# A change to a kernel

A Trainium2 kernel in raw Bass. Each change is traced through the code before it is run; then its result is given, and at the end why.

## The inputs

From the reference program:

~~~python
D_MODEL = 1024
BATCH = 1
SEQ = 512
DEPTH = 2
EPS = 1e-6
HEAD_DIM = 64
Q_BLOCK = 128
LRU_WIDTH = 512
LRU_BLOCKS = 8
LRU_BLOCK = LRU_WIDTH // LRU_BLOCKS
CONV_WIDTH = 4
LRU_C = 8.0
NSA_HEADS = 8
NSA_KV_GROUPS = 2
NSA_HPG = NSA_HEADS // NSA_KV_GROUPS
CMP_LEN = 32
CMP_STRIDE = 16
CMP_HIDDEN = 128
SLC_LEN = 64
SLC_TOPN = 8
WIN = 512
FORCE_SCORE = 1e4
DSA_HEADS = 16
DSA_KV_HEADS = 2
DSA_HPG = DSA_HEADS // DSA_KV_HEADS
IDX_HEADS = 8
IDX_DIM = 64
IDX_TOPK_MAX = 256
D_FF = -(-8 * D_MODEL // (3 * 256)) * 256
NSA_Q = NSA_HEADS * HEAD_DIM
NSA_KV = NSA_KV_GROUPS * HEAD_DIM
IN0_SIZES = (LRU_WIDTH, LRU_WIDTH, NSA_Q, NSA_KV, NSA_KV, NSA_KV, NSA_KV, NSA_KV, NSA_KV, NSA_HEADS * 3)
IN0 = sum(IN0_SIZES)
MIX0 = LRU_WIDTH + NSA_Q
IN1_SIZES = (DSA_HEADS * HEAD_DIM, DSA_KV_HEADS * HEAD_DIM, DSA_KV_HEADS * HEAD_DIM, IDX_HEADS * IDX_DIM, IDX_DIM, IDX_HEADS)
IN1 = sum(IN1_SIZES)
MIX1 = DSA_HEADS * HEAD_DIM
A_WIDTH = D_MODEL // 2
CHUNK = 128
BLOCK = 128
def setup_inputs(seed=0):
    out = dict(first_inputs(seed))
    for name, value in second_inputs(seed + 1).items():
        if name != "x":
            out[name + "_2"] = value
    return out
def setup_inputs(seed=0):
    import zlib
    import numpy as np
    out = dict(_drawn_inputs(seed))
    spreads = {}
    factors = {'l0_norm_mix': 3.32,
     'l0_norm_ffn': 2.95,
     'l0_mod_b': 2.993,
     'l0_conv_b': 4.936,
     'l0_lru_ba': 8.0,
     'l0_lru_bx': 8.0,
     'l0_cmp_pe_k': 7.447,
     'l0_cmp_w1_k': 2.783,
     'l0_cmp_w2_k': 2.684,
     'l1_norm_mix': 3.877,
     'l1_norm_ffn': 2.92,
     'l1_mod_b': 4.042,
     'even_norm_g_2': 3.423,
     'even_b_in_2': 3.221,
     'even_v_ln_g_2': 8.0,
     'even_v_ln_b_2': 8.0,
     'even_b_s_2': 6.364,
     'even_conv_b_2': 3.26,
     'even_conv_ln_g_2': 16.002,
     'even_conv_ln_b_2': 16.433,
     'odd_norm_g_2': 8.0,
     'ffn_norm_g_2': 3.054,
     'ffn_conv_b_2': 3.133,
     'final_norm_g_2': 8.092}
    for name, (base, spread) in spreads.items():
        noise = np.random.default_rng([zlib.crc32(name.encode()), seed]).standard_normal(out[name].shape)
        drawn = base * np.exp(spread * noise) if base else spread * noise
        out[name] = jnp.asarray(drawn.astype(out[name].dtype))
    for name, factor in factors.items():
        out[name] = (out[name] * factor).astype(out[name].dtype)
    return out
~~~

## The kernel

This version passes the check below. Parts that the changes do not touch are left out, as marked.

~~~python
from contextlib import ExitStack
import numpy as np
import concourse.bass as bass
from concourse import mybir
F32 = mybir.dt.float32
F32R = mybir.dt.float32r
ALU = mybir.AluOpType
ACT = mybir.ActivationFunctionType
AX_X = mybir.AxisListType.X
P = 128
D = 1024
T = 512
KB = D // P
QB = T // P
HD = 64
# ... lines 16 to 23 left out
LC = LRU // P
CMP_LEN, CMP_STRIDE, NCMP = 32, 16, (T - 32) // 16 + 1
# ... lines 26 to 35 left out
P_KC, P_VC = 0, 1
P_AX = 2
P_Q0 = P_AX + LC
# ... lines 39 to 94 left out
def build(nc, A):
    with ExitStack() as ctx:
        base = (nc.sbuf_base + 63) // 64 * 64
        place = [base]
        def sb(name, shape, dt=F32, at=None):
            size = int(np.prod(shape[1:])) * 4
            where = place[0] if at is None else at
            if at is None:
                place[0] += (size + 63) // 64 * 64
            return nc.alloc_sbuf_tensor_at(name, list(shape), dt, offset=where)
        def sem(name):
            return ctx.enter_context(nc.semaphore(name))
        bank = [ctx.enter_context(nc.psum_tensor(f"bank{n}", [P, 512], F32)) for n in range(8)]
# ... lines 108 to 110 left out
        x = sb("x", [P, KB, T])
        hx = place[0]
        h_hi = sb("h_hi", [P, KB, T], F32R)
        h_lo = sb("h_lo", [P, KB, T], F32R)
        raw = sb("raw", [P, RING, KB * P])
        mx = place[0] + 2 * RING * KB * P * 4
        w_hi = sb("w_hi", [P, RING, KB * P], F32R)
        w_lo = sb("w_lo", [P, RING, KB * P], F32R)
        assert place[0] == mx
        modraw = sb("modraw", [P, 2, KB * P])
        modsum = sb("modsum", [P, SUMS, P])
        cols = sb("cols", [P, N_COLS])
        ident = sb("ident", [P, P])
        ones = sb("ones", [P, P])
        modv = sb("modv", [P, 2 * MOD])
        gains = sb("gains", [P, 4 * KB])
        plain = sb("plain", [P, 2])
        csil = sb("csil", [P, KB])
        root = sb("root", [P, 6 * QB])
# ... lines 130 to 136 stand in the diff
        wg_hi = sb("wg_hi", [P, KB, 24], F32R)
        wg_lo = sb("wg_lo", [P, KB, 24], F32R)
        gT = sb("gT", [P, T])
        cst = sb("cst", [P, 4, QB, 8])
        vdiag = sb("vdiag", [P, 4, HD])
        small = sb("small", [P, QB, 24])
        gx = place[0]
        g_hi = sb("g_hi", [P, KB, T], F32R)
        g_lo = sb("g_lo", [P, KB, T], F32R)
# ... lines 146 to 150 left out
        def g(name, shape, kib, dt=F32):
            return sb(name, shape, dt, at=gx + int(kib * 1024))
        def v(name, shape, kib):
            return sb(name, shape, at=vx + int(kib * 1024))
        def s(name, shape, kib):
            return sb(name, shape, at=sx + int(kib * 1024))
        first_mods = [sb(f"first_mods{n}", [P, 4, KB * P], at=at)
# ... lines 158 to 170 left out
        orow2 = v("orow2", [P, QB, D], 16)
        prob = s("prob", [P, 4, T], 8)
        probT = s("probT", [P, 4, T], 16)
# ... lines 174 to 183 stand in the diff
        hid = v("hid", [P, 2, 64], 18.75)
        hidT = v("hidT", [P, P], 19.5)
        kdiag = v("kdiag", [P, 64], 19.25)
        vtok0 = v("vtok0", [P, QB, 256], 20)
        lruw = s("lruw", [P, 2, LC, HD], 0)
# ... lines 189 to 192 left out
        sp = sb("sp", [P, 6, LC])
# ... lines 194 to 198 left out
        k1 = sb("k1", [P, T], at=mx)
# ... lines 200 to 212 left out
        diag16 = sb("diag16", [P, 16, P], at=mask_at)
# ... lines 214 to 218 left out
        q3 = sb("q3", [P, KB, T], at=hx)
        k3 = sb("k3", [P, KB, T], at=hx + 16 * 1024)
# ... lines 221 to 226 left out
        first_landed = [sem(f"first_landed{n}") for n in range(BATCHES)]
        first_added = sem("first_added")
        consts_landed = sem("consts_landed")
# ... lines 230 to 235 stand in the diff
        small_landed = sem("small_landed")
        filled = sem("filled")
        hi_ready = sem("hi_ready")
        lo_ready = sem("lo_ready")
        panel_done = sem("panel_done")
        bank_free = sem("bank_free")
# ... lines 242 to 288 left out
        hid_ready = sem("hid_ready")
# ... lines 290 to 408 left out
        OT_WIDE = [2, 4, 4]
# ... lines 410 to 427 left out
        def _(sp_):
# ... lines 429 to 433 left out
            def load_pair(m, after):
                sp_.wait_ge(mod_summed, after)
                sp_.dma_start(modraw[:, :, :], A["pairs"][m]).then_inc(mod_landed, 16)
            def load_first(n):
                sp_.dma_start(first_mods[n][:, :, :], A["first"][n]).then_inc(first_landed[n], 16)
            sp_.dma_start(cols[:, :], A["cols"]).then_inc(consts_landed, 16)
            sp_.dma_start(x[:, :, :], A["x"]).then_inc(x_landed, 16)
# ... lines 441 to 446 left out
            sp_.dma_start(modraw[:, :, :], A["pairs"][0]).then_inc(mod_landed, 16)
# ... lines 448 to 489 left out
        def _(pe):
# ... lines 491 to 512 left out
            def by_k(p, m_hi, m_lo, ready, ks):
                for k in ks:
                    pe.wait_ge(h_lo_ready, ready + k + 1)
                    for slot in range(p % RING, p % RING + 3):
                        if k == 0:
                            pe.wait_ge(lo_ready, p + slot - p % RING + 1)
                            if p >= RING:
                                pe.wait_ge(bank_free, p + slot - p % RING - RING + 1)
# ... lines 521 to 523 left out
                        if k == KB - 1:
                            m.then_inc(panel_done, 1)
            def panel(p, slot, m_hi, m_lo, nk=KB, moving=None):
                pe.wait_ge(lo_ready, p + 1)
                if not isinstance(p, int) or p >= RING:
                    pe.wait_ge(bank_free, p - RING + 1)
# ... lines 530 to 534 left out
                m.then_inc(panel_done, 1)
            def token_panels(p):
                pe.wait_ge(lo_ready, p + 2)
                pe.wait_ge(bank_free, p - RING + 2)
# ... lines 539 to 546 left out
                m.then_inc(panel_done, 2)
# ... lines 548 to 559 left out
            def two_first(p, m_hi, m_lo, size, f):
                for ks in (range(size - 1), range(size - 1, size)):
                    for q in (p, p + 1):
                        at = q % RING
                        if ks[0] == 0:
                            pe.wait_ge(lo_ready, q + 1)
                            pe.wait_ge(bank_free, q - RING + 1)
# ... lines 567 to 570 left out
                        if ks[0]:
                            m.then_inc(panel_done, 1)
# ... lines 573 to 631 left out
            def attention(run, p_out):
# ... lines 633 to 649 left out
                def values(n):
# ... lines 651 to 653 left out
                    for b, copied in enumerate((pt_even, pt_odd)):
                        pe.wait_ge(copied, at + n + 1)
                        for j in range(last + 1):
                            m = pe.matmul(bank[4 + n % 2][:, HD * b:HD * b + HD],
# ... lines 658 to 660 left out
                def turn_out(m, i, r):
# ... lines 662 to 665 left out
                    wide, to = OT_WIDE[run], turned(run, m)
                    for f in range(wide):
                        tr = pe.transpose(to[:, P * f:P * f + P], block_out(run, i, wide * r + f), ident[:, :])
                    tr.then_inc(ot_done, 1)
                def out_part(p, ks):
                    slot, (m_hi, m_lo) = p % RING, OUT_IN[run]
                    if ks[0] == 0:
                        pe.wait_ge(lo_ready, p + 1)
                        pe.wait_ge(bank_free, p - RING + 1)
# ... lines 675 to 677 left out
                    if ks[-1] == KB - 1:
                        m.then_inc(panel_done, 1)
# ... lines 680 to 721 left out
            def lru_gates(c):
                pe.wait_ge(conv_ready, c + 1)
                pe.wait_ge(lru_landed, 16)
                for w in range(2):
                    for b in range(2):
                        m = pe.matmul(bank[4 + w][HD * b:HD * b + HD, :], lruw[HD * b:HD * b + HD, w, c, :],
# ... lines 728 to 740 stand in the diff
                for k in range(KB):
                    m = three(bank[5][0:24, :], wg_hi[:, k, :], wg_lo[:, k, :], h_hi[:, k, :], h_lo[:, k, :],
                              k == 0, k == KB - 1)
                m.then_inc(gate_done, 1)
            def hidden_and_gates_turned():
                pe.transpose(bank[4][:, 0:P], hidT[:, :], ident[:, :]).then_inc(hid_turned, 1)
# ... lines 747 to 750 left out
            def second_layer():
                for gr in range(2):
                    pe.matmul(bank[4][HD * gr:HD * gr + HD, 32 * gr:32 * gr + 32], w2[:, 0, :],
                              hid[:, 0, 32 * gr:32 * gr + 32], start=True, stop=True)
                for r in range(4):
                    m = pe.matmul(bank[4][32 * r:32 * r + 32, 64 + HD * r:64 + HD * r + HD],
# ... lines 757 to 776 left out
            for p in range(3, P_VS):
# ... lines 778 to 782 left out
                if p == 4:
                    pe.wait_ge(hid_ready, 1)
# ... lines 785 to 791 left out
                elif p == 7:
                    pe.wait_ge(hid_ready, 2)
# ... lines 794 to 800 left out
                elif p == 10:
                    pe.wait_ge(cmp_ready, 1)
                    pe.wait_ge(bank_free, P_AGATE)
# ... lines 804 to 826 left out
            pe.wait_ge(bank_free, P_OUT0)
# ... lines 828 to 839 left out
            pe.wait_ge(bank_free, P_Q1)
            for m in range((QB - 1) * IDX_HEADS // 2):
# ... lines 842 to 844 left out
                for b in range(2):
                    rows_ = slice(HD * b, HD * b + HD)
                    pe.matmul(bank[4 + 2 * (m % 2) + b][:, 0:P * (i + 1)], qi[rows_, c, P * i:P * i + P],
                              kiT[rows_, 0:P * (i + 1)], start=True, stop=True).then_inc(idx_done, 1)
            panels(P_Q1, KB + 1, h_hi, h_lo)
            pe.wait_ge(bank_free, P_OUT1)
# ... lines 851 to 854 left out
            for k_range in (range(KB - 1), range(KB - 1, KB)):
                for p in (P_AG, P_AG + 1):
                    slot = p % RING
                    if k_range[0] == 0:
                        pe.wait_ge(lo_ready, p + 1)
                        pe.wait_ge(bank_free, p - RING + 1)
# ... lines 861 to 864 left out
                    if k_range[0]:
                        m.then_inc(panel_done, 1)
            column_sums_twice()
            def k_blocks(p, ks, ready):
                slot = p % RING
                if ks[0] == 0:
                    pe.wait_ge(lo_ready, p + 1)
                    pe.wait_ge(bank_free, p - RING + 1)
                for k in ks:
# ... lines 874 to 877 left out
                    if k == KB - 1:
                        m.then_inc(panel_done, 1)
# ... lines 880 to 884 left out
            def taps_of_chunk3(ks):
                pe.wait_ge(diag_ready, 1)
                pe.wait_ge(rb4_ready, 1)
                pe.wait_ge(bank_free, P_V2)
# ... lines 889 to 908 left out
            for c in range(4):
                pe.wait_ge(bank_free, P_U + c + 1)
# ... lines 911 to 950 left out
            pe.wait_ge(bank_free, P_OUT3)
# ... lines 952 to 957 left out
        def _(act):
            def split_hi(p, slot=None, landed=None):
# ... lines 960 to 964 left out
                if not isinstance(p, int) or p >= RING:
                    act.wait_ge(panel_done, p - RING + 1)
# ... lines 967 to 969 left out
            def square(r, n, src, scale=1.0):
                if n >= 2:
                    act.wait_ge(squares_added, ADD_AT[r] + n - 1)
                act.activation(sq[:, n % 2, :], src, ACT.Square, scale=scale).then_inc(squares_ready, 1)
# ... lines 974 to 987 left out
            def project(p0, r):
                for n in range(KB):
                    if n < KB - 1:
                        split_hi(p0 + n + RING)
                    act.wait_ge(bank_free, p0 + n + 1)
                    square(r, n, x[:, n, :])
                split_hi(p0 + KB - 1 + RING)
            def project_folded(p0, r):
                for n in range(KB):
                    act.wait_ge(bank_free, p0 + n + 1)
# ... lines 998 to 1004 left out
            def ffn(layer, p0, r):
                f, p = FC * layer, p0
                for part, size in enumerate(PARTS):
                    with act.Fori(0, size // 2) as it:
                        for a in range(2):
                            slot = (p + 2 * a) % RING
                            if layer < 2:
                                act.wait_ge(panel_done, it * 4 + (p + 2 * a + 1))
# ... lines 1013 to 1070 left out
            act.dma_start(ident[:, :], A["ident"]).then_inc(consts_landed, 16)
# ... lines 1072 to 1079 left out
                split_hi(p)
            act.wait_ge(sums_ready, 1)
            for j in range(QB):
                m = act.activation(root[:, j:j + 1], bank[j][:, 0:1], ACT.Sqrt, bias=EPS, scale=1.0 / D)
# ... lines 1084 to 1093 stand in the diff
                act.wait_ge(panel_done, p + 1)
                if p == P_Q0:
                    act.wait_ge(bank_free, P_Q0)
                if p < P_AGATE:
                    out = q0[:, p - P_Q0, :]
                elif p < P_KS:
                    out = ya[:, p - P_AGATE, :]
                else:
                    out = (ksT if p == P_KS else kwT)[:, :]
# ... lines 1103 to 1112 stand in the diff
                act.activation(inp[:, c, :], bank[5][:, :], ACT.Sigmoid, bias=col("bx", c)).then_inc(lsig_ready, 1)
            def lru_decays(cs):
                for c in cs:
                    act.wait_ge(lsig_ready, 2 * c + 2)
# ... lines 1117 to 1124 left out
                    act.activation(rt[:, c, 0:T], rt[:, c, 0:T], ACT.Sqrt).then_inc(lsqrt_ready, 1)
            for p in range(P_OUT0):
                if p == 2:
                    act.wait_ge(small_landed, 16)
# ... lines 1129 to 1135 stand in the diff
                    act.wait_ge(gate_done, 1)
                    act.activation(gT[0:24, :], bank[5][0:24, :], ACT.Sigmoid).then_inc(gate_sig, 1)
                elif p == 7:
                    hidden_gelu(1)
                    act.dma_start(mask[:, :, :], A["causal"]).then_inc(masks_landed, 16)
# ... lines 1141 to 1157 left out
                elif p == 16:
                    act.wait_ge(bank_free, P_AGATE + LC)
                    for c in range(LC):
                        act.activation(ya[:, c, :], ya[:, c, :], ACT.Gelu_apprx_tanh).then_inc(agelu_ready, 1)
                if P_Q0 <= p < P_VS:
                    copy_out(p)
                split_hi(p + RING)
            act.wait_ge(panel_done, P_OUT0)
# ... lines 1166 to 1183 left out
            act.dma_start(wsT[:, :, :], A["wsT"]).then_inc(layer2_landed, 16)
            act.dma_start(rows[:, :, :], A["rows"]).then_inc(layer2_landed, 16)
            act.dma_start(bs[:, :, :], A["bs"]).then_inc(layer2_landed, 16)
# ... lines 1187 to 1204 left out
            for c in range(4):
# ... lines 1206 to 1208 left out
                act.wait_ge(panel_done, p + 1)
                if c >= 2:
                    act.wait_ge(bank_free, p - 3)
# ... lines 1212 to 1223 left out
            act.wait_ge(bank_free, P_U)
            act.activation(v2t[:, :, :], v2t[:, :, :], ACT.Gelu_apprx_tanh).then_inc(v_gelu, 1)
# ... lines 1226 to 1233 left out
            for c in range(4):
                act.wait_ge(bank_free, P_U + c + 1)
                act.activation(u2[:, c, :], u2[:, c, :], ACT.Gelu_apprx_tanh, bias=col("bu", c)).then_inc(u_ready, 1)
# ... lines 1237 to 1251 left out
            act.dma_start(rope[:, :, :], A["rope"]).then_inc(rope_landed, 16)
            act.dma_start(mask[:, :, :], A["dilated"]).then_inc(masks_landed, 16)
            take_root(7)
            ffn(2, P_FFN2, 7)
            for p in range(P_Q3, P_V3):
                n = p - P_Q3
                act.wait_ge(panel_done, p + 1)
# ... lines 1259 to 1277 left out
            for k in range(KB):
                act.wait_ge(yout_ready, k + 1)
                act.dma_start(A["out"][k], yout[:, k, :]).then_inc(yout_stored, 16)
            act.wait_ge(yout_stored, 16 * KB)
        @block.vector
        def _(dve):
            MUL, ADD, SUB = ALU.mult, ALU.add, ALU.subtract
            def panel_ready(p):
                dve.wait_ge(panel_done, p + 1)
            def copy_out(p, out):
                panel_ready(p)
                dve.tensor_copy(out, bank[p % RING][:, :]).then_inc(bank_free, 1)
            def tokens_of(p, half):
                return bank[p % RING + half][:, :].rearrange("p (j n) -> p j n", j=2)
            def copy_tokens(p, out, at, times=None):
                panel_ready(p + 1)
                for half in range(2):
                    to = out[:, 2 * half:2 * half + 2, at:at + 2 * P]
                    if times is None:
                        dve.tensor_copy(to, tokens_of(p, half)).then_inc(bank_free, 1)
                    else:
                        each = times[:, 2 * half:2 * half + 2].rearrange("p (j o) -> p j o", o=1)
                        dve.tensor_tensor(to, tokens_of(p, half), each.broadcast_to((P, 2, 2 * P)), MUL)\
                            .then_inc(bank_free, 1)
            def add_square(r, n, into=None):
# ... lines 1303 to 1306 left out
                else:
                    dve.drain()
                    dve.tensor_tensor(into[:, :], into[:, :], sq[:, n % 2, :], ADD).then_inc(squares_added, 1)
            def acc_done():
                dve.drain()
                dve.sem_inc(acc_ready, 1)
# ... lines 1313 to 1340 left out
            def norm_h(r, after_rstd=None):
# ... lines 1342 to 1345 left out
                def low(k):
                    dve.wait_ge(h_hi_ready, at + k + 1)
                    dve.scalar_tensor_tensor(out=h_lo[:, k, :], in0=tn[:, k % 2, :], scalar=shift(r, k),
                                             in1=h_hi[:, k, :].bitcast(F32), op0=ADD, op1=SUB).then_inc(h_lo_ready, 1)
# ... lines 1350 to 1359 left out
            def add_x(p, n, scale_by):
                panel_ready(p)
                dve.scalar_tensor_tensor(out=x[:, n, :], in0=bank[p % RING][:, :], scalar=scale_by, in1=x[:, n, :],
                                         op0=MUL, op1=ADD).then_inc(bank_free, 1)
# ... lines 1364 to 1373 left out
            def project_folded(layer, p0, r, is_ffn=False):
# ... lines 1375 to 1392 left out
                if r == 5:
                    dve.sem_inc(acc_ready, 1)
            def conv3(layer, it, p, tap, out, n_col):
                name, slot = ("fw2", "fb2") if layer == 2 else ("fw3", "fb3"), p % RING
                dve.wait_ge(panel_done, it * 4 + (p + 1))
# ... lines 1398 to 1411 left out
            def ffn(layer, p0, r):
# ... lines 1413 to 1418 left out
                for part, size in enumerate(PARTS):
                    dve.drain()
                    with dve.Fori(0, size // 2) as it:
                        for a in range(2):
                            pg, pu = p + 2 * a, p + 2 * a + 1
                            if layer < 2:
                                dve.wait_ge(silu_ready, it * 2 + (f + a + 1))
                                dve.wait_ge(panel_done, it * 4 + (pu + 1))
# ... lines 1427 to 1429 left out
                                dve.sem_inc(bank_free, 2)
                            else:
                                n_col = it * 2 + (f - FC * layer + a)
                                conv3(layer, it, pg, 0, cgate[:, a, :], n_col).then_inc(bank_free, 1)
                                dve.drain()
                                dve.sem_inc(cgate_ready, 1)
                                conv3(layer, it, pu, 1, cval[:, :], n_col).then_inc(bank_free, 1)
# ... lines 1437 to 1568 left out
            def sum_in_steps(n):
                m, k = PAIR_AT[IN_ATTENTION[n // KB]], n % KB
                to = modsum[:, 2 * (m % 2):2 * (m % 2) + 2, :]
# ... lines 1572 to 1589 left out
            dve.sem_inc(filled, 1)
# ... lines 1591 to 1610 left out
            dve.scalar_tensor_tensor(out=sp[:, 4, :], in0=sp[:, 4, :], scalar=1.0, in1=sp[:, 2, :], op0=ADD, op1=MUL)
            dve.tensor_scalar(sp[:, 3, :], lam, -1.0, 0.0, MUL, ALU.max)
            dve.drain()
            dve.scalar_tensor_tensor(out=sp[:, 5, :], in0=sp[:, 4, :], scalar=2.0, in1=sp[:, 3, :], op0=MUL, op1=ADD)
# ... lines 1615 to 1623 left out
            def first_h(n):
                dve.wait_ge(mod_used, n + 1)
                dve.tensor_tensor(by_part(modv[:, 0:2 * KB], n), FIRST_BANK[n][:, 0:4].rearrange("p (w k) -> p w k", w=2),
                                  by_part(cols[:, COLS["modb"]:COLS["modb"] + 2 * KB], n), ADD).then_inc(first_added, 1)
                dve.drain()
                at = COLS["g0mix"] + 2 * n
                dve.scalar_tensor_tensor(out=gains[:, 2 * n:2 * n + 2], in0=modv[:, KB + 2 * n:KB + 2 * n + 2], scalar=1.0,
                                         in1=cols[:, at:at + 2], op0=ADD, op1=MUL)
# ... lines 1632 to 1638 left out
                for k in (2 * n, 2 * n + 1):
                    dve.wait_ge(h_hi_ready, k + 1)
                    dve.scalar_tensor_tensor(out=h_lo[:, k, :], in0=tn[:, k % 2, :], scalar=shift(0, k),
                                             in1=h_hi[:, k, :].bitcast(F32), op0=ADD, op1=SUB).then_inc(h_lo_ready, 1)
# ... lines 1643 to 1654 left out
            def lru_conv(c):
                dve.drain()
                dve.tensor_scalar(xc[:, c, :], axp[:, c, 0:T], col("lconv", c), col("lconvb", c), MUL, ADD)
                for k in range(1, TAPS_LRU):
                    dve.drain()
                    m = dve.scalar_tensor_tensor(out=xc[:, c, :], in0=axp[:, c, k:k + T], scalar=col("lconv", LC * k + c),
                                                 in1=xc[:, c, :], op0=MUL, op1=ADD)
                m.then_inc(conv_ready, 1)
            def lru_scan(c):
# ... lines 1664 to 1671 left out
                dve.scalar_tensor_tensor(out=inp[:, c, 1:T], in0=a[:, 1:T], scalar=1.0, in1=inp[:, c, 1:T],
                                         op0=ADD, op1=MUL)
                dve.drain()
                dve.tensor_tensor_scan(xc[:, c, :], a, inp[:, c, :], 0.0, MUL, ADD).then_inc(scanned, 1)
            def recurrence_gated(c):
                dve.wait_ge(agelu_ready, c + 1)
                dve.drain()
                dve.tensor_tensor(ya[:, c, :], ya[:, c, :], xc[:, c, :], MUL).then_inc(y_ready, 1)
            def recurrence_low(c):
# ... lines 1681 to 1693 stand in the diff
            def per_head(column):
                return column.rearrange("p i h -> p (i h)").rearrange("p (h o) -> p h o", o=1).broadcast_to((P, QB * 8, 32))
            def turned_copies():
# ... lines 1697 to 1700 left out
            def diagonals():
                dve.wait_ge(cmp_done, 1)
                for gr in range(2):
                    rows_ = slice(HD * gr, HD * gr + HD)
                    dve.tensor_copy(kdiag[rows_, 32 * gr:32 * gr + 32], bank[4][rows_, 32 * gr:32 * gr + 32])
                for r in range(4):
                    rows_ = slice(32 * r, 32 * r + 32)
                    dve.tensor_copy(vdiag[rows_, r, :], bank[4][rows_, 64 + HD * r:64 + HD * r + HD])
                dve.drain()
                dve.sem_inc(cmp_ready, 1)
            def compressed_max():
                dve.wait_ge(masks_landed, 16)
                dve.wait_ge(cs_done, 1)
                for i in range(QB):
                    m = dve.tensor_tensor(
                        cprob[:, i, :, :],
                        bank[4 + i // 2][:, 256 * (i % 2):256 * (i % 2) + 256].rearrange("p (h n) -> p h n", n=32),
                        cmask[:, i:i + 1, :].broadcast_to((P, 8, 32)), ADD)
# ... lines 1719 to 1725 left out
            def compressed_factors():
                dve.wait_ge(cexp_ready, 1)
                dve.tensor_reduce(total.rearrange("p i h -> p (i h)"), heads, AX_X, ADD)
# ... lines 1729 to 1738 left out
            def compressed_out(i):
                dve.wait_ge(cpv_done, i + 1)
                dve.tensor_tensor(orow[:, i, :].rearrange("p (c b d) -> p c b d", b=2, d=HD),
# ... lines 1742 to 1757 stand in the diff
                elif p == 9:
                    turned_copies()
                elif p == 10:
                    diagonals()
# ... lines 1762 to 1767 left out
                    compressed_out(1)
                elif p == 16:
                    compressed_out(2)
# ... lines 1771 to 1779 stand in the diff
                    dve.wait_ge(bank_free, P_VS)
                    copy_tokens(P_VS, vtok0, 0)
                if p == 3:
# ... lines 1783 to 1787 left out
                    lru_scan(1)
                elif p == 16:
                    lru_scan(2)
                    lru_scan(3)
                    recurrence_gated(2)
                    recurrence_gated(3)
            dve.wait_ge(masks_landed, 32)
            add_mods(MOD_FIRST, AT_ATTENTION)
            attention(0, sum_in_steps)
            project(0, P_OUT0, 1)
            add_mods(AT_ATTENTION, MOD)
            set_gains(1)
            norm_h(1)
            sum_mods(P_FFN0 + 1)
# ... lines 1802 to 1806 left out
            for p in range(P_QI, P_V1):
                copy_out(p, qi[:, p - P_QI, :])
            panel_ready(P_V1 + 1)
            for half in range(2):
                both = tokens_of(P_V1, half)
                dve.tensor_copy(small[:, 2 * half:2 * half + 2, 0:IDX_HEADS], both[:, :, P:P + IDX_HEADS])
                dve.tensor_copy(v1t[:, 2 * half:2 * half + 2, :], both[:, :, 0:P]).then_inc(bank_free, 1)
            copy_out(P_KI, kiT[:, :])
            dve.drain()
            for n in range((QB - 1) * IDX_HEADS):
# ... lines 1817 to 1821 left out
                dve.scalar_tensor_tensor(out=score, in0=irel[:, n % 4, 0:w], scalar=small[:, i, hh:hh + 1],
                                         in1=mask[:, i, 0:w] if hh == 0 else score, op0=MUL, op1=ADD)\
# ... lines 1824 to 1835 left out
            for p in range(P_Q1, P_OUT1):
                copy_out(p, q1[:, p - P_Q1, :] if p < P_K1 else k1[:, :])
# ... lines 1838 to 1886 left out
            for c in range(4):
# ... lines 1888 to 1897 left out
                dve.sem_inc(bank_free, 2)
# ... lines 1899 to 1902 left out
            for p in (P_V2, P_V2 + 2):
                at = P * (p - P_V2)
                panel_ready(p + 1)
                for j in range(QB):
# ... lines 1907 to 1909 left out
                    if j % 2:
                        m.then_inc(bank_free, 1)
# ... lines 1912 to 1919 left out
            dve.sem_inc(var_ready, 1)
# ... lines 1921 to 1929 left out
            for j in range(QB):
                dve.scalar_tensor_tensor(out=v2t[:, j, :], in0=v2t[:, j, :], scalar=lnst[:, j, 9:10], in1=rows[:, 2, :],
                                         op0=MUL, op1=ADD)
            dve.drain()
            dve.sem_inc(vln_ready, 1)
            undrained.clear()
            for c in range(4):
                panel_ready(P_U + c)
                dve.tensor_tensor(u2[:, c, :], bank[(P_U + c) % RING][:, :], rb[:, :], MUL).then_inc(bank_free, 1)
# ... lines 1939 to 1943 left out
            for c in range(4):
# ... lines 1945 to 1947 left out
                dve.tensor_tensor(ysp[:, c % 2, :].rearrange("p (j t) -> p j t", j=QB),
                                  bank[(P_U + c) % RING][:, :].rearrange("p (j t) -> p j t", j=QB),
                                  bs[:, c:c + 1, :].broadcast_to((P, QB, P)), ADD).then_inc(bias_added, 1)
# ... lines 1951 to 1968 left out
            for c in range(4):
                dve.scalar_tensor_tensor(out=cout[:, c, :], in0=bank[MEAN_BANK][:, :], scalar=-1.0 / 512, in1=cout[:, c, :],
                                         op0=MUL, op1=ADD).then_inc(centred, 1)
# ... lines 1972 to 1992 left out
            invert_root(8)
            dve.wait_ge(rstd_ready, 9)
            dve.wait_ge(rope_landed, 16)
            for w in range(2):
                dve.tensor_tensor(rope[:, w, :], rope[:, w, :], bank[6][:, :], MUL)
            dve.drain()
            dve.wait_ge(masks_landed, 48)
            def rotate(n):
                out = q3[:, n, :] if n < KB else k3[:, n - KB, :]
                dve.drain()
                dve.tensor_tensor(rot2[:, :], rot[:, n % 2, :], rope[:, 1, :], MUL).then_inc(rot_done, 1)
                dve.drain()
                dve.tensor_tensor(out, out, rot2[:, :], ADD)
            for p in range(P_Q3, P_V3):
# ... lines 2007 to 2009 left out
                dve.tensor_tensor(out, bank[p % RING][:, :], rope[:, 0, :], MUL).then_inc(bank_free, 1)
# ... lines 2011 to 2015 left out
            dve.sem_inc(rot_done, 1)
# ... lines 2017 to 2025 left out
def panel_arrays(w):
    kb, nb = w.shape[0] // P, w.shape[1] // P
    out = np.zeros((nb, P, KB, P), np.float32)
    out[:, :, 0:kb] = w.reshape(kb, P, nb, P).transpose(2, 1, 0, 3)
    return out.reshape(nb, P, KB * P)
def pairs(w, n_pairs):
    return np.ascontiguousarray(w.reshape(w.shape[0], 2, n_pairs, HD).transpose(0, 2, 1, 3).reshape(w.shape[0], -1))
def rows_by_pairs(w, n_pairs):
    return pairs(w.T, n_pairs).T
def ffn_panels(wg, wu, wd):
    g, u, out, at = panel_arrays(wg), panel_arrays(wu), [], 0
    for size in PARTS:
        both = np.stack([g[at:at + size], u[at:at + size]], axis=1).reshape(2 * size, P, KB * P)
# ... lines 2039 to 2041 left out
def laid_out(a):
    f = {k: np.asarray(v) for k, v in a.items()}
# ... lines 2044 to 2049 left out
    parts += [panel_arrays(np.concatenate([w[0:LRU], rows_by_pairs(w[LRU:], 4)]))]
# ... lines 2051 to 2053 left out
    index_weights = np.zeros((D, P), np.float32)
    index_weights[:, 0:IDX_HEADS] = w[:, 1856:1864]
    parts += [panel_arrays(w[:, 1280:1792]), panel_arrays(w[:, 1152:1280]), panel_arrays(index_weights),
              panel_arrays(np.concatenate([ki, ki], axis=1)),
# ... lines 2058 to 2061 left out
    parts += [np.stack([za[8:12], za[12:16]], axis=1).reshape(8, P, KB * P), za[4:8], za[0:4],
# ... lines 2063 to 2067 left out
    out = {"panels": np.concatenate(parts)}
    assert out["panels"].shape[0] == N_PANELS
    mods = np.concatenate([panel_arrays(f["l0_mod_w"]), panel_arrays(f["l1_mod_w"])])
    out["first"] = np.stack([mods[[2 * n, 2 * n + 1, KB + 2 * n, KB + 2 * n + 1]] for n in range(BATCHES)]).transpose(0, 2, 1, 3)
    out["pairs"] = mods[MOD_FIRST:].reshape(PAIRS, 2, P, KB * P).transpose(0, 2, 1, 3)
    def c(v_):
        v_ = v_.reshape(-1, P)
        return v_.T
    b_in = f["even_b_in_2"][0]
    named = {
        "c": c(f["c"]), "g0mix": c(f["l0_norm_mix"]), "g0ffn": c(f["l0_norm_ffn"]), "g1mix": c(f["l1_norm_mix"]),
        "g1ffn": c(f["l1_norm_ffn"]), "modb": np.concatenate([c(f["l0_mod_b"]), c(f["l1_mod_b"])], axis=1),
# ... lines 2080 to 2087 left out
    out["cols"] = np.concatenate([named[k] for k in COLS], axis=1)
    assert out["cols"].shape == (P, N_COLS)
    out["x"] = f["x"][0].T.reshape(KB, P, T).transpose(1, 0, 2)
    def per_k(w_):
# ... lines 2092 to 2098 stand in the diff
    lru = np.zeros((2, HD, 2, LC, HD), np.float32)
    for b in range(2):
        for w_, name in enumerate(("l0_lru_wa", "l0_lru_wx")):
            lru[b, :, w_] = f[name].reshape(LC, 2, HD, HD)[:, b].transpose(1, 0, 2)
    out["lruw"] = lru.reshape(P, 2, LC, HD)
    out["wsT"] = f["even_w_s_2"][0].transpose(2, 0, 1)
    rows = np.stack([b_in[512:1024], f["even_v_ln_g_2"][0], f["even_v_ln_b_2"][0]])
    out["rows"] = np.broadcast_to(rows, (P, 3, 512))
    bs = f["even_b_s_2"][0].reshape(4, 2, 1, P)
    out["bs"] = np.broadcast_to(bs, (4, 2, HD, P)).transpose(1, 2, 0, 3).reshape(P, 4, P)
    t, k = np.arange(T)[:, None], np.arange(T)[None, :]
    by_block = lambda m: m.astype(np.float32).reshape(QB, P, -1).transpose(1, 0, 2)
    out["causal"] = by_block(np.where(k <= t, 0.0, NEG))
# ... lines 2112 to 2114 left out
    out["dilated"] = by_block(np.where(seen > 0, np.log(np.maximum(seen, 1)) / SCALE, NEG))
    ends = np.arange(NCMP) * CMP_STRIDE + CMP_LEN - 1
    cm = np.full((T, 32), NEG)
    cm[:, 0:NCMP] = np.where(ends[None, :] <= t, 0.0, NEG)
    out["cmask"] = by_block(cm)
    half = HD // 2
    inv = np.float32(10000.0) ** (-np.arange(half, dtype=np.float32) / np.float32(half))
    angle = np.arange(T, dtype=np.float32)[None, :] * inv[:, None]
    cos, sin = np.cos(angle), np.sin(angle)
    out["rope"] = np.stack([np.concatenate([cos] * 4), np.concatenate([-sin, sin] * 2)], axis=1).astype(np.float32)
    out["ident"] = np.eye(P, dtype=np.float32)
    return {k_: np.ascontiguousarray(v_) for k_, v_ in out.items()}
def kernel(**inputs):
# ... lines 2128 to 2131 left out
    A = {k: nc.dram_tensor(f"in_{k}", list(v.shape), mybir.dt.from_np(v.dtype), kind="ExternalInput").ap()
         for k, v in arrays.items()}
    A["out"] = nc.dram_tensor("out_0", [KB, P, T], F32, kind="ExternalOutput").ap()
    build(nc, A)
    r = run_bass_kernel_spmd(nc, [{f"in_{k}": v for k, v in arrays.items()}], core_ids=[0])
    out = r.results[0]["out_0"]
    return np.ascontiguousarray(out.reshape(D, T).T.reshape(1, T, D))
~~~

## The check

Each version is built for the chip and then run in the instruction-level simulator with its race detector on. The run must end, and the outputs must be finite and agree with the reference within bounds. A version can fail by a data race, a semaphore race, a deadlock, NaN or inf, wrong values, a read of memory that it has not written, or a refusal by the build. The simulator fills memory that was never written with NaN and refuses most reads of bytes that still belong to an earlier tile. The race detector takes semaphore waits and drains, with what follows from them, as order. Queue order serves between TensorE's matmuls and transposes, except in the row-tile case below; on another engine it does not order a compute instruction's write after an earlier compute instruction's read, whatever the distance. It also counts as data races, when nothing orders them, two engines on one PSUM bank and 32-partition quadrant, reads included; two matmuls from different row tiles of one tiling mode into one bank and quadrant; and two Pool instructions in which different Q7 cores both read or both write the same 16 partitions, the cores being counted from each operand's start partition. A wait on an engine's compute instruction covers its earlier compute instructions. Most reads of SBUF or PSUM bytes last written under another tensor's name are refused, padding included.

## Change 1, to the kernel above

~~~diff
--- before.py
+++ after.py
@@ -130,7 +130,7 @@
         gain45 = sb("gain45", [P, KB])
         mask_at = place[0]
         mask = sb("mask", [P, QB, T])
-        blocks = sb("blocks", [P, 2, CMP_LEN, 32], at=mask_at)
+        blocks = sb("blocks", [P, 2, CMP_STRIDE, 64], at=mask_at)
         cmask = sb("cmask", [P, QB, 32])
         stat = sb("stat", [P, 3, 64])
         w_small = sb("w_small", [P, KB, 24])
@@ -174,10 +174,8 @@
         axp = g("axp", [P, LC, T + 3], 0)
         ya = g("ya", [P, LC, T], 8.25)
         q0 = g("q0", [P, 4, T], 16.25)
-        kcT = g("kcT", [P, T], 24.25)
-        vcT = g("vcT", [P, T], 26.25)
         ksT = g("ksT", [P, T], 28.25)
-        w1 = v("w1", [P, CMP_LEN, P], 0)
+        w1 = v("w1", [P, 2, CMP_STRIDE, P], 0)
         kwT = v("kwT", [P, T], 16)
         w2 = v("w2", [P, 2, HD], 18)
         peT = v("peT", [P, 2, CMP_LEN], 18.5)
@@ -230,6 +228,7 @@
         x_landed = sem("x_landed")
         lru_landed = sem("lru_landed")
         w1_landed = sem("w1_landed")
+        pe_landed = sem("pe_landed")
         masks_landed = sem("masks_landed")
         layer2_landed = sem("layer2_landed")
         rope_landed = sem("rope_landed")
@@ -728,13 +727,11 @@
                                       xc[HD * b:HD * b + HD, c, :], start=True, stop=True)
                 m.then_inc(lgate_done, 1)
             def hidden(kv):
-                pe.wait_ge(w1_landed, 16 * (3 + kv))
+                pe.wait_ge(w1_landed, 32)
                 pe.wait_ge(blocks_ready, kv + 1)
-                for l in range(CMP_LEN):
-                    for gr in range(2):
-                        rows_, at = slice(HD * gr, HD * gr + HD), 64 * kv + 32 * gr
-                        m = pe.matmul(bank[4 + gr][at:at + 32, 0:P], blocks[rows_, kv, l, :], w1[rows_, l, :],
-                                      start=(l == 0), stop=(l == CMP_LEN - 1))
+                for l in range(CMP_STRIDE):
+                    m = pe.matmul(bank[4][64 * kv:64 * kv + 64, 0:P], blocks[:, kv, l, :], w1[:, kv, l, :],
+                                  start=(l == 0), stop=(l == CMP_STRIDE - 1))
                 m.then_inc(hid_done, 1)
             def gate_products():
                 pe.wait_ge(gate_split, 2)
@@ -1084,10 +1081,10 @@
             m.then_inc(root_ready, 1)
             act.dma_start(lruw[:, :, :, :], A["lruw"]).then_inc(lru_landed, 16)
             h_high(0)
-            act.dma_start(peT[:, :, :], A["pe"]).then_inc(w1_landed, 16)
+            act.dma_start(peT[:, :, :], A["pe"]).then_inc(pe_landed, 16)
             act.dma_start(w2[:, :, :], A["w2"]).then_inc(w1_landed, 16)
             act.wait_ge(mod_used, BATCHES)
-            act.dma_start(w1[:, :, :], A["w1"][0]).then_inc(w1_landed, 16)
+            act.dma_start(w1[:, :, :, :], A["w1"]).then_inc(w1_landed, 16)
             act.dma_start(w_small[:, :, 0:24], A["w_gates"]).then_inc(small_landed, 16)
             act.dma_start(cmask[:, :, :], A["cmask"]).then_inc(masks_landed, 16)
             def copy_out(p):
@@ -1103,10 +1100,8 @@
                 act.activation(out, bank[p % RING][:, :], ACT.Copy).then_inc(bank_free, 1)
             def hidden_gelu(kv):
                 act.wait_ge(hid_done, kv + 1)
-                for gr in range(2):
-                    at = 64 * kv + 32 * gr
-                    m = act.activation(hidT[at:at + 32, :], bank[4 + gr][at:at + 32, 0:P], ACT.Gelu_apprx_tanh)
-                m.then_inc(hid_ready, 1)
+                rows_ = slice(64 * kv, 64 * kv + 64)
+                act.activation(hidT[rows_, :], bank[4][rows_, 0:P], ACT.Gelu_apprx_tanh).then_inc(hid_ready, 1)
             def lru_sigmoids(c):
                 act.wait_ge(lgate_done, c + 1)
                 act.activation(rt[:, c, 0:T], bank[4][:, :], ACT.Sigmoid, bias=col("ba", c)).then_inc(lsig_ready, 1)
@@ -1129,7 +1124,6 @@
                     act.activation(wg_hi[:, :, :], w_small[:, :, :], ACT.Copy).then_inc(gate_split, 1)
                 elif p == 4:
                     hidden_gelu(0)
-                    act.dma_start(w1[:, :, :], A["w1"][1]).then_inc(w1_landed, 16)
                 elif p == 5:
                     lru_sigmoids(0)
                 elif p == 6:
@@ -1681,13 +1675,16 @@
                 dve.wait_ge(y_hi, c + 1)
                 of = (2, 3, 0, 1)[c]
                 dve.tensor_tensor(h_lo[:, of, :], ya[:, of, :], h_hi[:, of, :].bitcast(F32), SUB).then_inc(y_lo, 1)
-            def lay_blocks(kv, src):
-                runs = src[:, :].rearrange("p (n l) -> p l n", l=CMP_STRIDE)
-                for run in range(2):
-                    ls = slice(CMP_STRIDE * run, CMP_STRIDE * run + CMP_STRIDE)
-                    pos = peT[:, kv, ls].rearrange("p (l o) -> p l o", o=1)
-                    m = dve.tensor_tensor(blocks[:, kv, ls, 0:NCMP], runs[:, :, run:run + NCMP],
-                                          pos.broadcast_to((P, CMP_STRIDE, NCMP)), ADD)
+            def lay_blocks(kv):
+                dve.wait_ge(panel_done, kv + 1)
+                for gr in range(2):
+                    rows_ = slice(HD * gr, HD * gr + HD)
+                    runs = bank[kv][rows_, :].rearrange("p (n l) -> p l n", l=CMP_STRIDE)
+                    for run in range(2):
+                        to = slice(HD * run, HD * run + HD)
+                        pos = peT[rows_, kv, CMP_STRIDE * run:CMP_STRIDE * run + CMP_STRIDE].rearrange("p (l o) -> p l o", o=1)
+                        m = dve.tensor_tensor(blocks[to, kv, :, 32 * gr:32 * gr + NCMP], runs[:, :, run:run + NCMP],
+                                              pos.broadcast_to((HD, CMP_STRIDE, NCMP)), ADD)
                 m.then_inc(blocks_ready, 1)
             top, total, factor, gated = (cst[:, w, :, :] for w in range(4))
             heads = cprob[:, :, :, :].rearrange("p i h n -> p (i h) n")
@@ -1742,16 +1739,17 @@
                                   bank[4 + i % 2][:, :].rearrange("p (c b d) -> p c b d", b=2, d=HD),
                                   gated[:, i, :].rearrange("p (c b o) -> p c b o", b=2, o=1).broadcast_to((P, 4, 2, HD)),
                                   MUL).then_inc(co_done, 1)
-            dve.memset(blocks[:, :, :, NCMP:32], 0.0)
+            for gr in range(2):
+                dve.memset(blocks[:, :, :, 32 * gr + NCMP:32 * gr + 32], 0.0)
             for p in range(AHEAD):
                 sum_mods(p)
             for p in range(P_OUT0):
-                if p == P_VC:
-                    copy_out(p, vcT[:, :])
-                    dve.wait_ge(w1_landed, 48)
+                if p in (P_KC, P_VC):
+                    if p == P_KC:
+                        dve.wait_ge(pe_landed, 16)
+                    lay_blocks(p)
                     dve.drain()
-                    lay_blocks(0, kcT)
-                    lay_blocks(1, vcT)
+                    dve.sem_inc(bank_free, 1)
                 elif p == 2:
                     dve.wait_ge(gate_split, 1)
                     dve.tensor_tensor(wg_lo[:, :, :], w_small[:, :, :], wg_hi[:, :, :].bitcast(F32), SUB).then_inc(gate_split, 1)
@@ -1771,9 +1769,7 @@
                     compressed_out(3)
                 if p + AHEAD < P_OUT0:
                     sum_mods(p + AHEAD)
-                if p == P_KC:
-                    copy_out(p, kcT[:, :])
-                elif P_AX <= p < P_Q0:
+                if P_AX <= p < P_Q0:
                     copy_out(p, axp[:, p - P_AX, TAPS_LRU - 1:])
                     lru_conv(p - P_AX)
                 elif p == P_VW:
@@ -2092,7 +2088,7 @@
         return w_.reshape(KB, P, -1).transpose(1, 0, 2)
     out["w_gates"] = per_k(f["l0_w_in"][:, 2304:2328])
     w1 = np.stack([f["l0_cmp_w1_k"], f["l0_cmp_w1_v"]]).reshape(2, CMP_LEN, HD, P).transpose(0, 2, 1, 3)
-    out["w1"] = np.concatenate([w1, w1], axis=1)
+    out["w1"] = w1.reshape(2, HD, 2, CMP_STRIDE, P).transpose(2, 1, 0, 3, 4).reshape(P, 2, CMP_STRIDE, P)
     out["w2"] = np.stack([f["l0_cmp_w2_k"], f["l0_cmp_w2_v"]], axis=1)
     pe_ = np.stack([f["l0_cmp_pe_k"].T, f["l0_cmp_pe_v"].T], axis=1)
     out["pe"] = np.concatenate([pe_, pe_])
~~~

### Trace

1. The hunks, in order:
 - `blocks` goes from `[P, 2, CMP_LEN, 32]` to `[P, 2, CMP_STRIDE, 64]`, still at `mask_at`.
 - `kcT` and `vcT` go; `w1` becomes `[P, 2, CMP_STRIDE, P]` at v 0.
 - Semaphore `pe_landed` is new.
 - `hidden` waits `w1_landed` 32 and runs 16 matmuls into `bank[4][64*kv:64*kv+64, 0:P]`.
 - On ACT, `peT` signals `pe_landed`, one `w1` DMA replaces two, and `hidden_gelu` is one activation.
 - `lay_blocks(kv)` reads PSUM `bank[kv]` directly.
 - The memset covers two columns; the DVE loop calls `lay_blocks` at p = 0 and 1, then drains and increments `bank_free`.
 - The host `w1` is repacked.

2. Sizes. `blocks` was 2·32·32·4 = 8192 bytes per partition and is 2·16·64·4 = 8192. `w1` was 32·128·4 = 16384 and is 2·16·128·4 = 16384, so it still ends at v 16, where `kwT` starts. Removing two fixed-place tensors moves nothing else. Space closes.

3. Host layout. `w1` stacked is (kv, d, l, P). Reshaped to (2, 64, 2, 16, 128) it is (kv, d, run, l', P); `transpose(2, 1, 0, 3, 4)` gives (run, d, kv, l', P), then (128, 2, 16, 128). Partition 64·run + d holds the weight of l = 16·run + l'. It has the destination's shape.

4. Is `blocks` laid out to match? `runs` is (64, l 16, n 32) over t = 16n + l. Run 0 takes n 0..30 into partitions 0..63; run 1 takes n 1..31 into 64..127, so block n holds t = 16(n+1) + l' there, which is position 16 + l' of the window. The `peT` slice starts at 16·run. The group gr reads channel rows 64·gr and writes columns 32·gr..32·gr+30. `pe` is duplicated on both halves, so `peT[rows_, ...]` is right for gr = 1. The shapes are all (64, 16, 31). The sum over 128 partitions and 16 steps equals the old sum over 64 channels and 32 steps.

5. Output rows. Column 32·gr + n of the stationary operand lands on row 64·kv + 32·gr + n of bank 4. The old code used `at = 64 * kv + 32 * gr`, so `hidT` keeps its row meaning and `hidden_and_gates_turned` needs no change.

6. Is every byte of `blocks` written? The memset writes columns 31 and 63 for both kv and all l, on 128 partitions. In bytes these are 256·l + 124 and 256·l + 252, the same set as the old 128·l + 124 for 32 values of l. Therefore no new early write touches bytes under `mask_at`. Four instructions per kv fill the rest: (gr, run) = (0,0), (0,1), (1,0), (1,1). No NaN is left.

7. Operand legality in `lay_blocks`. One tensor input is in PSUM, which the Trainium skill's PSUM page allows (at most one), and the other is in SBUF. Both inputs start at 64·gr. The output starts at 64·run, which differs for (0,1) and (1,0). The Trainium skill's VectorE page models input and output start quadrants separately, and its refusal and its hang concern two SBUF inputs; there is only one here. Access is fp32 with element alignment, and three dims suffice.

8. Does the PSUM read race? `dve.wait_ge(panel_done, kv + 1)` precedes it. In `by_k`, k = 7 increments slots 0, 1, 2 in turn, so value 1 means bank 0 is complete and value 2 means bank 1. PE then works on other banks. The next write to bank 0 or 1 by a panel waits `bank_free`, which comes from `dve.sem_inc(bank_free, 1)` after `dve.drain()`. The counts stay 1 after p = 0 and 2 after p = 1, and `copy_out` for P_AX = 2..5 gives 6 = P_Q0, which ACT waits for. The increments remain one per panel.

9. `peT`: its DMA alone increments `pe_landed`, and DVE waits 16 before the first read. The DMA is issued after `h_high(0)` and before `act.wait_ge(mod_used, BATCHES)`, as formerly, so it does not depend on `lay_blocks`. `w1_landed` now receives w2's 16 and w1's 16, and 32 needs both; a full sum cannot be met by a part. The removed DVE wait of 48 covered `peT`, which `pe_landed` now covers. The `w1` DMA still stands behind `mod_used`, so overlap with the first mods is treated as before.

10. Could the earlier wait at p = 0 deadlock? The old loop ran `sum_mods(AHEAD)` before waiting for panel 0; the new one waits first. Panel 0 needs `lo_ready` 3 and `h_lo_ready` 8. The latter comes from `first_h`, written before the loop. Panels 0..2 need no `bank_free`. The SP load order is left out, so nothing printed ties the first panels to that sum.

11. PE reading `blocks`: `blocks_ready` is on the fourth instruction of each call, and a wait covers earlier instructions on DVE, the memset among them. Next writer there: `mask` is loaded by ACT after `hidden_gelu(1)`, which waits `hid_done` 2, so all matmul reads are over.

12. Bank 4. Hidden(0) now writes quadrants 0 and 1 of bank 4 instead of splitting over banks 4 and 5; hidden(1) writes quadrants 2 and 3. Does an earlier reader lie open? The old code wrote quadrants of both banks, and `lru_sigmoids` reads bank 4, then bank 5, over all partitions, so a wait that protected bank 5 covers bank 4 too. PE's waits `hid_ready` 1 at p = 4 and 2 at p = 7 protect the later overwrites. The exact call lines are left out. `start` clears a zero region of the two written quadrants only, so kv = 1 does not clear kv = 0. K = 128 means one row tile, removing the row-tile split. A 64-column output at partition 0 or 64 fits its column tile.

13. `hidden_gelu` reads 64 rows at 0 or 64 into the same rows of `hidT`, after `hid_done` kv + 1. All rows of `hidT` are written before the transpose, as `hid_ready` 2 shows.

14. Weighing: no fault was met. The riskiest new access is DVE's direct read of `bank[kv]`, closed by `dve.wait_ge(panel_done, kv + 1)` before it and by the drain and `sem_inc(bank_free, 1)` after it. What remains is the unseen SP order and unseen waits around bank 4. The forecast is a pass.

Verdict before the run: it passes the check (chance of passing: 86 in 100).

### Result

The version failed with a semaphore race.

~~~text
SemaphoreRace: DVE (I-14224) waits for semaphore $115 masks_landed >= 16, which can be met by Activation (I-10908) (incremented it to 16) and also by Activation (I-10944) (incremented it to 32): on hardware the wait may pass after either.
~~~

## Trying a fix

The message says that DVE's wait `masks_landed >= 16`, in `compressed_max`, can be met by two Activation DMAs: `cmask` (I-10908, to 16) and `mask` from `A["causal"]` (I-10944, to 32). DVE gets there after `cmp_ready`, by which time ACT may have issued the second DMA at p == 7. That increment is therefore not ordered after the wait, and must follow `cmask`'s. Before the change, `hidden(1)` waited for a second `w1` load issued behind `cmask`; likely its completion gave that order, through `hid_done` and `hidden_gelu(1)`. The change deleted that load, and the single `w1` DMA stands ahead of `cmask`. The repair must put `cmask`'s landing before the causal DMA. A wait on ACT does so directly, without relying on queue order. The other replaced count, `w1_landed` 32, counts all its DMAs; `pe_landed` has one.

~~~diff
--- before.py
+++ after.py
@@ -1132,4 +1132,5 @@
                 elif p == 7:
                     hidden_gelu(1)
+                    act.wait_ge(masks_landed, 16)
                     act.dma_start(mask[:, :, :], A["causal"]).then_inc(masks_landed, 16)
                 elif p == 8:
~~~

When ACT issues the causal DMA, `cmask` has delivered its full 16, so the second increment follows the one that DVE counts. ACT's own wait can be met only by `cmask`, because both later mask DMAs stand behind it on ACT. It cannot deadlock: `cmask` was issued earlier by the same engine and depends on nothing after it. Counts 32 and 48 and all space stay unchanged. The remaining risk is a second fault hidden by this one, around bank 4 or another lost order. Chance of passing: 86 in 100.

The patched version passed the check.

The run confirms that ACT's `act.wait_ge(masks_landed, 16)` before the causal DMA removes the race; the patched version was not run on a chip. It cures the fault and keeps the whole change. What it gives up is the overlap of the `cmask` and causal loads. The try's "must" is too strict: a semaphore of its own for `cmask`, with the later counts lowered by 16, would also end the race. The line that calls `compressed_max` is left out, so its place after `cmp_ready` is inferred; the message itself shows that the wait can be met by either load. The try called it only likely that the deleted `w1` load gave the old order; the printed lines show that path, but this run does not test it.

## Why change 1 failed

An increment that a wait does not count is safe when it is ordered after that wait, or after the increments that the wait counts. Before the change the second held: `hidden(1)` waited for `w1_landed` 64, so for the load issued at p == 4 behind `cmask`. By the Trainium skill's DMA page, loads over 128 partitions use all 16 engines, and each engine's increment lands after its earlier writes. Without that order, a chip could read stale `cmask`, though no chip run shows it.

The trace in hindsight. Step 9 stopped short, though what it states about the two `w1_landed` DMAs is true. It checked that 32 needs both, but did not ask what waiting on the removed `A["w1"][1]` load had ordered behind it. Step 11 came closest: it placed the causal load "after `hidden_gelu(1)`, which waits `hid_done` 2", but used this only for the readers of `blocks`. No step examined `masks_landed`.

Step 12's claim that a wait protecting bank 5 covers bank 4 is an inference rather than a proof, but the patched version keeps those lines and passed. The recounts of sizes and layout in steps 2 to 6 hold. Step 14 is false where it lists what remains: the lost order on `masks_landed` remained too, and the forecast of a pass failed on it.

To carry over. When a change removes or moves earlier a DMA whose completion is waited on, list the DMAs issued before it on the same queue. Where one of them shares a semaphore with a later DMA, check that the later increment is still ordered after the wait that does not count it, or after the increments which that wait counts. Otherwise restore such an order, or give the DMA a semaphore of its own.
